# A change to a kernel

A Trainium2 kernel in Tile. Each change is traced through the code before it is run; then its result is given, and at the end why.

## The inputs

From the reference program:

~~~python
D_MODEL = 1024
BATCH = 1
SEQ = 256
DEPTH = 2
HEAD_DIM = 64
N_HEADS = D_MODEL // HEAD_DIM
N_KV_HEADS = 4
GROUP = N_HEADS // N_KV_HEADS
ROPE_THETA = 10000.0
RMS_EPS = 1e-6
NEG_INF = -1e30
POS_INF = 1e30
IDX_HEADS = 8
IDX_DIM = HEAD_DIM
DSA_TOPK = 256
DSA_Q_BLOCK = 128
CMP_LEN = 32
CMP_STRIDE = 16
CMP_HIDDEN = 256
SLC_LEN = 64
SLC_TOPN = 16
WINDOW = 512
NSA_Q_BLOCK = 64
N_NSA_BRANCH = 3
D_FF = 256 * ((8 * D_MODEL // 3 + 255) // 256)
N_EXPERTS = 8
TOP_K_EXPERTS = 2
D_FF_EXPERT = 7 * D_MODEL // 2
N_A_LAYERS = max(1, DEPTH // 2)
N_B_LAYERS = DEPTH - N_A_LAYERS
N_DENSE_LAYERS = (DEPTH + 1) // 2
N_MOE_LAYERS = DEPTH // 2
A_WIDTHS = (N_HEADS * HEAD_DIM, N_KV_HEADS * HEAD_DIM, N_KV_HEADS * HEAD_DIM, IDX_HEADS * IDX_DIM, IDX_DIM, IDX_HEADS)
A_IN = sum(A_WIDTHS)
B_IN = N_HEADS * HEAD_DIM + N_NSA_BRANCH * N_HEADS
KV_WIDTH = 2 * N_NSA_BRANCH * N_KV_HEADS * HEAD_DIM
kernel_name = 'yoco_dsa_nsa_adaln_moe_trunk'
F32 = jnp.float32
~~~

The reference program's inputs, by name, type and shape:

~~~text
x: float32 [1, 256, 1024]
c: float32 [1, 1024]
positions: int32 [1, 256]
attn_gain: float32 [2, 1024]
ffn_gain: float32 [2, 1024]
w_ada: float32 [2, 1024, 6144]
b_ada: float32 [2, 6144]
a_w_in: float32 [1, 1024, 2120]
a_w_out: float32 [1, 1024, 1024]
b_w_q: float32 [1, 1024, 1072]
b_w_out: float32 [1, 1024, 1024]
kv_gain: float32 [1024]
w_kv_ada: float32 [1024, 2048]
b_kv_ada: float32 [2048]
w_kv: float32 [1024, 1536]
cmp_pe_k: float32 [32, 64]
cmp_w1_k: float32 [2048, 256]
cmp_w2_k: float32 [256, 64]
cmp_pe_v: float32 [32, 64]
cmp_w1_v: float32 [2048, 256]
cmp_w2_v: float32 [256, 64]
ffn_w_gate: float32 [1, 1024, 2816]
ffn_w_up: float32 [1, 1024, 2816]
ffn_w_down: float32 [1, 2816, 1024]
moe_w_router: float32 [1, 1024, 8]
moe_w_gate: float32 [1, 8, 1024, 3584]
moe_w_up: float32 [1, 8, 1024, 3584]
moe_w_down: float32 [1, 8, 3584, 1024]
final_gain: float32 [1024]
~~~

## The kernel

This version passes the check below. Parts that the changes do not touch are left out, as marked.

~~~python
from contextlib import ExitStack
import numpy as np
import concourse.bass as bass
import concourse.tile as tile
from concourse import mybir
from concourse.masks import make_identity
from concourse._compat import with_exitstack
F32 = mybir.dt.float32
F32R = mybir.dt.float32r
BF16 = mybir.dt.bfloat16
I32 = mybir.dt.int32
U32 = mybir.dt.uint32
# ... lines 13 to 15 left out
PSUM = bass.MemoryType.PSUM
D = 1024
SEQ = 256
NT = 2
# ... lines 20 to 26 left out
DFF = 2816
NE = 8
# ... lines 29 to 39 left out
def trunk(ctx: ExitStack, tc: tile.TileContext, I, out, dbg=None):
    nc = tc.nc
    V, S, G, T = nc.vector, nc.scalar, nc.gpsimd, nc.tensor
# ... lines 43 to 47 left out
    small = ctx.enter_context(tc.tile_pool(name="small", bufs=3))
    psum = ctx.enter_context(tc.tile_pool(name="ps", bufs=1, space=PSUM))
    hlp = ctx.enter_context(tc.tile_pool(name="hl", bufs=2))
    rawp = ctx.enter_context(tc.tile_pool(name="raw", bufs=8))
    xrp = ctx.enter_context(tc.tile_pool(name="xr", bufs=1))
    phA = ctx.enter_context(ExitStack())
    hls = [hlp, phA.enter_context(tc.tile_pool(name="hl2", bufs=2))]
    vec = phA.enter_context(tc.tile_pool(name="vec", bufs=1))
    up = phA.enter_context(tc.tile_pool(name="up", bufs=1))
    stAda = ExitStack()
    adap = stAda.enter_context(tc.tile_pool(name="ada", bufs=1))
    once, ring = [], [lambda: rawp.tile([128, 2048], F32, name="raw")]
    def raw_tile():
        if once:
            return once.pop(0)()
        ring.append(ring.pop(0))
# ... lines 64 to 71 stand in the diff
    nc.sync.dma_start(ccol, I["c"].rearrange("o (p j) -> (o p) j", j=8))
    cact = const.tile([128, 8], F32, name="cact")
    S.activation(cact, ccol, AF.Silu)
    identF = const.tile([128, 128], F32, name="identF")
    make_identity(nc, identF)
    identB = const.tile([128, 128], BF16, name="identB")
    make_identity(nc, identB)
    onesF = const.tile([128, 128], F32, name="onesF")
    G.memset(onesF, 1.0)
    cz = const.tile([128, 8, 32], F32, name="cz")
    G.memset(cz, 0.0)
    V.tensor_copy(cz[:, :, 0], cact)
    halves = const.tile([128, 2], F32, name="halves")
# ... lines 85 to 107 left out
    tp = ps_tp()
    T.transpose(tp[:, 0:40], vrow, identF[:40, :40])
    gcol = const.tile([128, 40], F32, name="gcol")
    V.tensor_copy(gcol, tp[:, 0:40])
    tp = ps_tp()
    T.transpose(tp[:, 0:112], brow, identF[:112, :112])
    bcol = const.tile([128, 112], F32, name="bcol")
    V.tensor_copy(bcol, tp[:, 0:112])
    act, wait = [cact], []
    def zero_of(dep):
        zero = small.tile([128, 1], F32, name="hold", bufs=6)
        V.tensor_scalar(zero.bitcast(I32), dep.bitcast(I32), 0, None, op0=ALU.bitwise_and)
# ... lines 120 to 122 left out
    def hold_ada(dep):
        act[0] = small.tile([128, 8], F32, name="act", bufs=2)
        V.tensor_scalar(act[0], cact, zero_of(dep), None, op0=ALU.add)
    def ada(pool, w, col):
        acc = pool.tile([128, 1024], F32, name="acc", bufs=2)
        wv = w.rearrange("(p j) n -> p j n", j=8)
        for j0 in range(0, 8, 2):
            r = raw_tile().rearrange("p (j n) -> p j n", j=2)
            nc.sync.dma_start(r, wv[:, j0:j0 + 2, col:col + 1024])
            for j in range(2):
# ... lines 133 to 135 left out
                else:
                    V.scalar_tensor_tensor(acc, r[:, j], cj, acc, op0=ALU.mult, op1=ALU.add)
            yield acc
    def cols(acc, n):
        p = ps_tp()
# ... lines 141 to 143 left out
    def as_shift(dst, p, b0):
        V.tensor_tensor(dst, p, b0, op=ALU.add)
    def as_scale(dst, p, b0, g):
        V.scalar_tensor_tensor(dst, p, 1.0, b0, op0=ALU.add, op1=ALU.add)
        V.tensor_tensor(dst, dst, g, op=ALU.mult)
# ... lines 149 to 161 left out
    def to_rows(dst):
        def end(acc):
            for n in range(2):
                c = slice(n * 512, (n + 1) * 512)
                p = ps_tp()
                T.matmul(p, onesF, acc[:, c], start=True, stop=True)
                V.tensor_tensor(dst[:, c], dst[:, c], p, op=ALU.add)
        return end
    ada_jobs = []
    def ada_job(pool, w, col, end):
        def steps():
            for acc in ada(pool, w, col):
                yield
            end(acc)
        ada_jobs.append(steps())
    def fill(n=1):
        while n > 0 and ada_jobs:
# ... lines 179 to 181 left out
            except StopIteration:
                ada_jobs.pop(0)
    def ada_row(pool, w, col, end, bufs):
        wv = w.rearrange("(p j) n -> p j n", j=8)
        for n in range(2):
            p = ps_y()
            for j0 in (0, 4):
# ... lines 189 to 193 left out
                yield
# ... lines 195 to 197 left out
    def row_to_cols(dst, b0, gain=None):
        def end(row, n):
            ns = slice(n * 4, n * 4 + 4)
# ... lines 201 to 207 left out
    def row_to_rows(dst):
        def end(row, n):
            p = ps_tp()
            T.matmul(p, onesF, row, start=True, stop=True)
            c = slice(n * 512, (n + 1) * 512)
            V.tensor_tensor(dst[:, c], dst[:, c], p, op=ALU.add)
        return end
    def ada_pe(pool, w, col, end, bufs=2):
        ada_jobs.append(ada_row(pool, w, col, end, bufs))
# ... lines 217 to 221 left out
    stats = []
    def new_stats(after=None):
        zero = small.tile([128, 1], F32, name="zero", bufs=2)
        if after is None:
            G.memset(zero, 0.0)
        else:
            V.tensor_scalar(zero.bitcast(I32), after.bitcast(I32), 0, None, op0=ALU.bitwise_and)
        S.activation(zero, zero, AF.Sqrt)
        stats.append((small.tile([128, NT, 2], F32, name="ss", bufs=2), zero))
    def stat(t, n):
        ss, zero = stats[-1]
        junk = small.tile([128, 512], BF16, name="junk", bufs=1)
        S.activation(junk, h[:, t, n * 512:(n + 1) * 512], AF.Square, bias=zero, accum_out=ss[:, t, n:n + 1])
    def rstd(t, rs):
        ss = stats[-1][0]
        V.tensor_tensor(rs, ss[:, t, 0:1], ss[:, t, 1:2], op=ALU.add)
        V.tensor_scalar(rs, rs, 1.0 / D, EPS, op0=ALU.mult, op1=ALU.add)
        S.activation(rs, rs, AF.Sqrt)
        V.reciprocal(rs, rs)
    def rms(n=0, jobs=False):
        xr = xrp.tile([128, 2048], F32, name="xr").rearrange("p (t d) -> p t d", t=NT)
        res = []
        for t in range(NT):
            rs = small.tile([128, 1], F32, name="rs", bufs=4)
            rstd(t, rs)
            V.tensor_scalar(xr[:, t], h[:, t], rs, None, op0=ALU.mult)
            res.append(xr[:, t])
        if n:
            hold(*[(zero_of(rs), None)] * n)
        if jobs:
            hold_ada(rs)
        return res
    def split(hi, lo, src, zero=None, zhi=None):
# ... lines 255 to 260 left out
        else:
            V.scalar_tensor_tensor(lo, src, zero, hi.bitcast(F32), op0=ALU.add, op1=ALU.subtract)
    def new_u():
        return up.tile([128, 8, SEQ], F32R, name="uh"), up.tile([128, 8, SEQ], F32R, name="ul")
    def mod_T(xn, Ac, Bc, u=None, kks=range(4)):
        uh, ul = u or new_u()
        for kk in kks:
            p = ps_tp()
# ... lines 269 to 272 left out
            for i in range(2):
                k = kk * 2 + i
                pk = p[:, i * 256:(i + 1) * 256]
                u = small.tile([128, SEQ], F32, name="u", bufs=2)
                S.activation(uh[:, k], pk, AF.Identity, bias=Bc[:, k:k + 1], scale=Ac[:, k:k + 1])
                V.tensor_scalar(u, pk, Ac[:, k:k + 1], Bc[:, k:k + 1], op0=ALU.mult, op1=ALU.add)
                V.tensor_tensor(ul[:, k], u, uh[:, k].bitcast(F32), op=ALU.subtract)
        return uh, ul
    def stream(src, K, n, fills=0):
        sv = src.rearrange("(k p) n -> p k n", p=128)
        step = min(K, 4 if 256 < n < 512 else 2048 // n)
        for k in range(0, K, step):
# ... lines 285 to 288 left out
            yield k, kn, rv
    HLW = 1024
    def split_parts(rv, kk, n):
        step = max(1, HLW // n)
        for k in range(0, kk, step):
            kn = min(step, kk - k)
            hls.append(hls.pop(0))
            wh, wl = (hls[0].tile([128, HLW], F32R, name=x) for x in ("wh", "wl"))
            whv = wh[:, 0:kn * n].rearrange("p (k n) -> p k n", k=kn)
            wlv = wl[:, 0:kn * n].rearrange("p (k n) -> p k n", k=kn)
            split(whv, wlv, rv[:, k:k + kn], *(wait.pop(0) if wait else ()))
            for i in range(kn):
                yield k + i, whv[:, i], wlv[:, i]
    def parts(src, K, n, fills=0):
        for k0, kk, rv in stream(src, K, n, fills):
            for k, wh, wl in split_parts(rv, kk, n):
                yield k0 + k, wh, wl
    def mm3(dst, xh, xl, wh, wl, start, stop):
        T.matmul(dst, xh, wh, start=start, stop=False)
        T.matmul(dst, xl, wh, start=False, stop=False)
        T.matmul(dst, xh, wl, start=False, stop=stop)
    def proj(uh, ul, src, n, K=8, fills=0, tail=0):
        pt = [ps_mm() for _ in range(NT)]
        held = []
        for k, wh, wl in parts(src, K, n, fills):
            held.append((k, wh, wl))
            if k < K - tail or k == K - 1:
                for t in range(NT):
                    s = slice(t * 128, (t + 1) * 128)
# ... lines 318 to 321 left out
    def rope(ps, t, nh, dst, pool, dup=False, w=512):
# ... lines 323 to 328 left out
        if nh == 9:
            q, k = dst
            V.tensor_tensor(q.rearrange("p (n d) -> p n d", d=HD), t1[:, 0:8], t2[:, 0:8], op=ALU.add)
            V.tensor_tensor(k.rearrange("p (u d) -> p u d", u=2), t1[:, 8:9].to_broadcast([128, 2, HD]),
                            t2[:, 8:9].to_broadcast([128, 2, HD]), op=ALU.add)
        elif dup:
            V.tensor_tensor(dst.rearrange("p (n u d) -> p n u d", n=nh, u=2),
                            t1[:, :, None, :].to_broadcast([128, nh, 2, HD]),
                            t2[:, :, None, :].to_broadcast([128, nh, 2, HD]), op=ALU.add)
        else:
            V.tensor_tensor(dst.rearrange("p (n d) -> p n d", d=HD), t1, t2, op=ALU.add)
    def transposes(srcs):
        p = ps_tp()
        for i, s in enumerate(srcs):
            T.transpose(p[:, i * 128:(i + 1) * 128], s, identF)
        return p
    def residual(pt_of, gate, t, n):
        c = slice(n * 512, (n + 1) * 512)
        V.tensor_tensor(pt_of, pt_of, gate[:, c], op=ALU.mult)
        V.tensor_tensor(h[:, t, c], h[:, t, c], pt_of, op=ALU.add)
        stat(t, n)
    prowf = const.tile([2, 128], F32, name="prowf")
    V.tensor_copy(prowf, prow)
    tp = ps_tp()
    T.transpose(tp[:, 0:2], prowf, identF[:2, :2])
    pos = const.tile([128, 2], F32, name="pos")
    V.tensor_copy(pos, tp[:, 0:2])
# ... lines 356 to 368 left out
    V.tensor_scalar(red, red, MAGIC, None, op0=ALU.add)
    V.tensor_scalar(red, red, MAGIC, None, op0=ALU.subtract)
    for cst in (C1, C2, C3):
        V.scalar_tensor_tensor(ang, red, -cst, ang, op0=ALU.mult, op1=ALU.add)
# ... lines 373 to 376 left out
    V.tensor_scalar(red, red, -1.0, float(np.pi / 2), op0=ALU.mult, op1=ALU.add)
# ... lines 378 to 387 left out
    pts = [[ps_mm() for _ in range(NT)] for _ in IDXC]
    for q in range(2):
        p = ps_y()
        for j0 in range(0, 8, 2):
            r = raw_tile().rearrange("p (i j n) -> p i j n", i=2, j=2)
            for i in range(2):
                c0 = 1024 * (1 - i) + q * 512
                nc.sync.dma_start(r[:, i], wv0[:, j0:j0 + 2, c0:c0 + 512])
# ... lines 396 to 400 left out
            if q == 0 and j0 == 0:
                for t in range(NT):
                    nc.sync.dma_start(h[:, t], x_src[:, t])
                new_stats()
                for t in range(NT):
                    for n in range(2):
                        stat(t, n)
# ... lines 408 to 410 left out
        p = ps_tp()[:, 0:8].rearrange("p (k i) -> p k i", i=2)
        for k in range(4):
            T.matmul(p[:, k], srow[:, k * 128:(k + 1) * 128], halves, start=True, stop=True)
        ks = slice(q * 4, q * 4 + 4)
# ... lines 415 to 417 left out
        for (c0, n), pt in zip(IDXC, pts):
            src = w_in[q * 512:(q + 1) * 512, c0:c0 + n]
            for k, wh, wl in parts(src, 4, n):
                for t in range(NT):
                    s = slice(t * 128, (t + 1) * 128)
# ... lines 423 to 427 left out
    ap_ = stA.enter_context(tc.tile_pool(name="attA", bufs=1))
# ... lines 429 to 437 left out
    for t in range(NT):
        s = slice(t * 128, (t + 1) * 128)
# ... lines 440 to 450 left out
    for t in range(NT):
        nk = (t + 1) * 128
        sc = ap_.tile([128, SEQ], F32, name="sc", bufs=2)[:, 0:nk]
        for iq in range(2):
            pp = [ps_mm() for _ in range(2)]
            for j in range(2):
                for i in range(2):
                    hs = slice(i * 64, (i + 1) * 64)
                    T.matmul(pp[i][:, j * 256:j * 256 + nk], iqT[hs, iq * 2 + j, t * 128:(t + 1) * 128], ikT[hs, 0:nk],
                             start=True, stop=True)
            for i in range(2):
                rl = ap_.tile([128, 2, SEQ], F32, name="pe", bufs=2)
                S.activation(rl[:, :, 0:nk], pp[i].rearrange("p (j k) -> p j k", j=2)[:, :, 0:nk], AF.Relu)
                for j in range(2):
                    ih = (iq * 2 + j) * 2 + i
                    V.scalar_tensor_tensor(sc, rl[:, j, 0:nk], iw[:, t, ih:ih + 1],
                                           cb[:, 256 - nk:256] if ih == 0 else sc, op0=ALU.mult, op1=ALU.add)
        scs.append(sc)
# ... lines 469 to 476 left out
    for n in range(2):
# ... lines 478 to 484 left out
        V.tensor_tensor(selB[n], sc, cb[:, 128 - n * 128:256], op=ALU.add)
# ... lines 486 to 500 left out
    for t in range(NT):
        nk = (t + 1) * 128
        ts = slice(t * 128, (t + 1) * 128)
        for gg in range(2):
            po = ps_y()
            for g in (gg * 2, gg * 2 + 1):
                fill(1)
                pp = [ps_mm()[:, 0:2 * nk].rearrange("p (j k) -> p j k", j=2) for _ in range(2)]
                for j in range(2):
                    for i in range(2):
                        T.matmul(pp[i][:, j], identB, selB[t], start=True, stop=False)
                    for i in range(2):
                        hs = slice(i * 64, (i + 1) * 64)
                        T.matmul(pp[i][:, j], qT[hs, g * 2 + j, ts], kT[hs, g, 0:nk], start=False, stop=True)
                pT = []
                for i in range(2):
                    mx = small.tile([128, 2], F32, name="mx")
                    V.tensor_reduce(mx, pp[i], axis=AX.X, op=ALU.max, negate=True)
                    pe = ap_.tile([128, 2, SEQ], F32, name="pe", bufs=2)
                    sm = small.tile([128, 2], F32, name="sm")
                    for j in range(2):
                        S.activation(pe[:, j, 0:nk], pp[i][:, j], AF.Exp, bias=mx[:, j:j + 1], accum_out=sm[:, j:j + 1])
                    rs = small.tile([128, 2], F32, name="rs2")
# ... lines 524 to 527 left out
                    pT.append(ap_.tile([128, 584], F32, name="xi", bufs=4))
# ... lines 529 to 535 left out
            gs = slice(gg * 4, gg * 4 + 4)
# ... lines 537 to 549 left out
        sg = pool.tile([128, 512], F32, name="sg", bufs=sgb)
# ... lines 551 to 561 left out
    fp = stF.enter_context(tc.tile_pool(name="ffn", bufs=1))
# ... lines 563 to 577 left out
    def ffn_down(blocks, ht, last=False):
        c0 = blocks[0][0]
# ... lines 580 to 584 left out
        if not ff:
            ff.append(fp.tile([128, 2048], F32, name="ff").rearrange("p (t d) -> p t d", t=NT))
        for nn in range(2):
            c = slice(nn * 512, (nn + 1) * 512)
            py = [ps_y() for _ in range(NT)]
# ... lines 590 to 606 left out
    chunks = [(c, min(512, DFF - c)) for c in range(0, DFF, 512)]
    pend, ht = [], []
    for c0, n in chunks:
# ... lines 610 to 614 left out
        if len(pend) == 2:
            ffn_down(pend, ht)
            pend, ht = [], []
# ... lines 618 to 639 left out
    V.tensor_copy(wrb, p[:, 0:NE])
    V.tensor_tensor(wr, wr, Af1[:, :, None].to_broadcast([128, 8, NE]), op=ALU.mult)
# ... lines 642 to 649 left out
    for sfx in "kv":
        perow = cmp_.tile([16, 128], F32, name="perow", bufs=1)
        nc.sync.dma_start(perow, I["cmp_pe_" + sfx].rearrange("(j u) d -> j (u d)", u=2))
        p = ps_tp()
# ... lines 654 to 686 left out
    for kt, sfx in zip(KT2, "kv"):
        X = cmp_.tile([128, 16, NKV, NCMP], F32, name="X", bufs=2)
        pe_ = peT[sfx]
        for a in range(2):
            src = kt[:, :, 16 * a:16 * a + 240].rearrange("p g (n b u) -> p b g n u", n=15, b=8)
            for b in range(8):
                V.tensor_scalar(X[:, a * 8 + b], src[:, b, :, :, 0], pe_[:, a * 8 + b:a * 8 + b + 1], None, op0=ALU.add)
        Xs.append(X)
    ph = ps_mm()
    w1s = [stream(I["cmp_w1_" + sfx], 16, 256, fills=1) for sfx in "kv"]
    for pieces in zip(*w1s):
        j0, jn, _ = pieces[0]
        for j in range(j0, j0 + jn):
            for i, (X, (_, _, rv)) in enumerate(zip(Xs, pieces)):
# ... lines 701 to 703 left out
    hid = [hr[0:60], hr[64:124]]
# ... lines 705 to 708 left out
    for i, hr in enumerate(hid):
        p = ps_tp()
# ... lines 711 to 713 left out
        hd = cmp_.tile([128, 2, NKV, 32], F32, name="hid", bufs=2)
# ... lines 715 to 717 left out
        hidT.append(hd)
    p = ps_tp()
# ... lines 720 to 727 left out
    p = ps_tp()
# ... lines 729 to 734 left out
    for hi in range(4):
        rows = slice(hi * 32, hi * 32 + 32)
        V.tensor_copy(VCP[rows, :, hi // 2, (hi % 2) * 64:(hi % 2 + 1) * 64],
                      p[rows, 0:256].rearrange("p (g d) -> p g d", g=4))
# ... lines 739 to 742 left out
    sg = bp.tile([128, NT, NH, 3], F32, name="sgate")
# ... lines 744 to 753 left out
    def compressed(gg, t, ps):
        ts = slice(t * 128, (t + 1) * 128)
        rs_ = slice(gg * 4, gg * 4 + 4)
        pp = [ps()[:, 0:60].rearrange("p (r n) -> p r n", r=4) for _ in range(2)]
        for r in range(4):
            pr = gg * 4 + r
            for i in range(2):
                hs = slice(i * 64, (i + 1) * 64)
                T.matmul(pp[i][:, r], qT[hs, pr, ts], kcT[hs, pr // 2], start=True, stop=True)
        s = cp.tile([128, 2, 4, NCMP], F32, name="scmp", bufs=1)
        for i in range(2):
            V.tensor_tensor(s[:, i], pp[i], cbias[:, t, None, :].to_broadcast([128, 4, NCMP]), op=ALU.add)
        sv = s.rearrange("p i r n -> p (i r) n")
        mx = small.tile([128, 8], F32, name="mx16", bufs=2)
        V.tensor_reduce(mx, sv, axis=AX.X, op=ALU.max)
        V.tensor_tensor(sv, sv, mx[:, :, None].to_broadcast([128, 8, NCMP]), op=ALU.subtract)
        S.activation(sv, sv, AF.Exp)
        sm = small.tile([128, 8], F32, name="sm16", bufs=2)
        V.tensor_reduce(sm, sv, axis=AX.X, op=ALU.add)
        rs = small.tile([128, 8], F32, name="rs16", bufs=2)
        V.reciprocal(rs, sm)
        rsv = rs.rearrange("p (i r) -> p i r", i=2)
# ... lines 776 to 781 left out
        yield
        p = transposes([pc[:, g * 4:(g + 1) * 4].rearrange("p i n -> p (i n)") for g in range(2)])
        S.copy(pcT[:, gg * 2:gg * 2 + 2, ts], p[:, 0:256].rearrange("p (g q) -> p g q", g=2))
    for c0, n, nh in ((768, 304, 4), (0, 512, 8), (512, 256, 4)):
        pt = proj(uh, ul, w_q[:, c0:c0 + n], n, fills=1)
        for t in range(NT):
            if n == 304:
                gx = small.tile([128, 48], F32, name="gx")
                S.activation(gx, pt[t][:, 256:304], AF.Exp, scale=-1.0)
                V.tensor_scalar(gx, gx, 1.0, None, op0=ALU.add)
# ... lines 792 to 795 left out
            S.activation(qT[:, c0 // 128:c0 // 128 + nh // 2, t * 128:(t + 1) * 128],
                         p[:, 0:nh * HD].rearrange("p (i t) -> p i t", t=128), AF.Copy, scale=0.125)
        if c0 == 0:
            first = compressed(0, 0, ps_y)
            next(first)
    next(first, None)
# ... lines 802 to 804 left out
    for gg in range(2):
        for t in range(NT):
            nk = (t + 1) * 128
            kbs = t + 1
            ts = slice(t * 128, (t + 1) * 128)
            po = ps_y()
            cnext = iter(()) if gg and t else compressed(gg or t, 1 - t, ps_mm)
            for g in (gg * 2, gg * 2 + 1):
                next(cnext, None)
                pT = [cp.tile([128, 4, 2, 128], F32, name="pT", bufs=4) for _ in range(2)]
                for j in range(2):
                    pr = g * 2 + j
                    pp = [ps_mm()[:, 0:2 * nk].rearrange("p (b k) -> p b k", b=2) for _ in range(2)]
                    for i in range(2):
                        hs = slice(i * 64, (i + 1) * 64)
# ... lines 820 to 823 left out
                    for i in range(2):
                        hd = pr * 2 + i
                        mx = small.tile([128, 2], F32, name="mx")
                        V.tensor_reduce(mx, pp[i], axis=AX.X, op=ALU.max, negate=True)
                        pe = bp.tile([128, 512], F32, name=("rq", "t1")[i], bufs=2).rearrange("p (b k) -> p b k", b=2)
                        sm = small.tile([128, 2], F32, name="sm")
                        for b in range(2):
                            S.activation(pe[:, b, 0:nk], pp[i][:, b], AF.Exp, bias=mx[:, b:b + 1], accum_out=sm[:, b:b + 1])
                        rs = small.tile([128, 2], F32, name="rs2")
                        V.reciprocal(rs, sm)
                        V.tensor_tensor(rs, rs, sg[:, t, hd, 1:3], op=ALU.mult)
                        for b in range(2):
                            V.tensor_scalar(pe[:, b, 0:nk], pe[:, b, 0:nk], rs[:, b:b + 1], None, op0=ALU.mult)
# ... lines 837 to 849 left out
            gs = slice(gg * 4, gg * 4 + 4)
            S.copy(oh[:, gs, ts], pov)
            V.tensor_tensor(ol[:, gs, ts], pov, oh[:, gs, ts].bitcast(F32), op=ALU.subtract)
    stB.close()
    raw2 = ctx.enter_context(tc.tile_pool(name="raw2", bufs=3, side="right"))
    mq = ctx.enter_context(tc.tile_pool(name="moeq", bufs=1, side="right"))
    latep = ctx.enter_context(tc.tile_pool(name="late", bufs=1, side="right"))
# ... lines 857 to 867 left out
    rs = mq.tile([128, NT], F32, name="rsr")
    sel = mq.tile([128, NT, NE], F32, name="sel")
    gate = mq.tile([128, NT, NE], F32, name="egate")
    rk = mq.tile([128, NT, NE], F32, name="rk")
    lgp = [ps_y() for _ in range(NT)]
    pick2 = []
    def router(n):
        for t in range(NT):
            for k in range(n * 4, n * 4 + 4):
                T.matmul(lgp[t][:, 0:NE], hT[:, k, t * 128:(t + 1) * 128], wr[:, k], start=(k == 0), stop=(k == 7))
    def turned(t, n):
        ts = slice(t * 128, (t + 1) * 128)
        p = transposes([h[:, t, (n * 4 + i) * 128:(n * 4 + i + 1) * 128] for i in range(4)])
        (V.tensor_copy if t else S.copy)(hT[:, n * 4:n * 4 + 4, ts], p.rearrange("p (i q) -> p i q", i=4))
    def choose(t):
        lg = mq.tile([128, NE], F32, name="lg", bufs=2)
        V.scalar_tensor_tensor(lg, lgp[t][:, 0:NE], rs[:, t:t + 1], wrb, op0=ALU.mult, op1=ALU.add)
        if "lg" in dbg:
            nc.sync.dma_start(dbg["lg"][:, t], lg)
        m8 = small.tile([128, 8], F32, name="m8")
        V.max(m8, lg)
        ix = small.tile([128, 8], U32, name="ix")
        V.max_index(ix, m8, lg)
        ixf = small.tile([128, 2], F32, name="ixf")
        V.tensor_scalar(ixf, ix[:, 0:2], 1.0, None, op0=ALU.add)
        m0 = small.tile([128, NE], F32, name="m0")
        m1_ = small.tile([128, NE], F32, name="m1")
        V.tensor_scalar(m0, io[:, 0:NE], ixf[:, 0:1], None, op0=ALU.is_equal)
        V.tensor_scalar(m1_, io[:, 0:NE], ixf[:, 1:2], None, op0=ALU.is_equal)
        V.tensor_tensor(sel[:, t], m0, m1_, op=ALU.add)
        pick2.append((m8, m0, m1_))
        p = ps_tp()
        T.matmul(p[:, 0:NE], tri, sel[:, t], start=True, stop=(t == 0))
        if t == 1:
            T.matmul(p[:, 0:NE], onesF, sel[:, 0], start=False, stop=True)
        V.tensor_tensor(rk[:, t], p[:, 0:NE], sel[:, t], op=ALU.mult)
    new_stats(sm[:, 0:1])
    for n in range(2):
        pt = proj(oh, ol, I["b_w_out"][0][:, n * 512:(n + 1) * 512], 512, tail=4 * n)
        for t in range(NT):
            residual(pt[t], ga1, t, n)
            turned(t, n)
            if n == 1:
                rstd(t, rs[:, t:t + 1])
                S.activation(xh[:, t], h[:, t], AF.Copy, scale=rs[:, t:t + 1])
        router(n)
    first = zero_of(rs[:, 1:2])
    for t in range(NT):
        choose(t)
    hold((first, None), *[(zero_of(rk[:, 1, 0:1]), first)] * 7)
# ... lines 918 to 921 left out
    mp = ctx.enter_context(tc.tile_pool(name="moe", bufs=1))
    main, wide = ring[0], lambda: raw2.tile([128, 2048], F32, name="raw")
    more = lambda: raw4.tile([128, 2048], F32, name="raw")
    once[:] = [main] * 2 + [lambda: raw3.tile([128, 2048], F32, name="raw")] + [main] * 6 + [wide] * 3 \
        + [lambda: xrp.tile([128, 2048], F32, name="xr"), lambda: latep.tile([128, 2048], F32, name="late")] + [more] * 2
    ring[:] = [main] * 8 + [wide] * 3 + [more] * 2
    def gates(dep):
        zero = zero_of(dep)
        for t, (m8, m0, m1_) in enumerate(pick2):
            w = small.tile([128, 4], F32, name="w4")
            V.scalar_tensor_tensor(w[:, 0:1], m8[:, 1:2], zero, m8[:, 0:1], op0=ALU.add, op1=ALU.subtract)
            S.activation(w[:, 1:2], w[:, 0:1], AF.Exp)
            V.tensor_scalar(w[:, 0:1], w[:, 1:2], 1.0, None, op0=ALU.add)
# ... lines 935 to 937 left out
            V.scalar_tensor_tensor(gate[:, t], m1_, w[:, 3:4], m0, op0=ALU.mult, op1=ALU.add)
    SLOTS = [128] * 4 + [64] * 4
    ORDER = [0, 4, 1, 5, 2, 6, 3, 7]
    rkS = mq.tile([128, NT, NE], F32, name="rkS")
    gateS = mq.tile([128, NT, NE], F32, name="gateS")
    place, over = {0: 0}, []
    def rank():
        p = ps_tp()
        for t in range(NT):
            T.matmul(p[:, 0:NE], onesF, sel[:, t], start=(t == 0), stop=(t == 1))
        cnt = mp.tile([128, NE], F32, name="cnt", bufs=1)
        V.tensor_copy(cnt, p[:, 0:NE])
        key = mp.tile([128, NE], F32, name="key", bufs=1)
        V.scalar_tensor_tensor(key, cnt, 8.0, io[:, 0:NE], op0=ALU.mult, op1=ALU.subtract)
        V.tensor_scalar(key[:, 0:1], key[:, 0:1], 1e5, None, op0=ALU.add)
        k8 = mp.tile([128, 8], F32, name="k8", bufs=1)
        V.max(k8, key)
        ix = mq.tile([128, 8], U32, name="place")
        V.max_index(ix, k8, key)
        ixf = mp.tile([128, NE], F32, name="ixp", bufs=1)
        V.tensor_scalar(ixf, ix, 1.0, None, op0=ALU.add)
        one = mp.tile([128, NE, NE], F32, name="one", bufs=1)
        V.tensor_tensor(one, io[:, None, 0:NE].to_broadcast([128, NE, NE]),
                        ixf[:, :, None].to_broadcast([128, NE, NE]), op=ALU.is_equal)
        cS = mp.tile([128, NE], F32, name="cS", bufs=1)
        for dst, src in ((cS, cnt), *[(d[:, t], x[:, t]) for d, x in ((rkS, rk), (gateS, gate)) for t in range(NT)]):
            w = mp.tile([128, NE, NE], F32, name="byplace", bufs=1)
            V.tensor_tensor(w, one, src[:, None, :].to_broadcast([128, NE, NE]), op=ALU.mult)
            V.tensor_reduce(dst, w, axis=AX.X, op=ALU.add)
        mx = mp.tile([128, 2], F32, name="cmax", bufs=1)
        V.tensor_reduce(mx, cS.rearrange("p (u r) -> p u r", u=2), axis=AX.X, op=ALU.max)
        V.tensor_scalar(mx[:, 1:2], mx[:, 1:2], 64.0, mx[:, 0:1], op0=ALU.add, op1=ALU.max)
        cint = mq.tile([128, 1], I32, name="cint")
        V.tensor_copy(cint, mx[:, 1:2])
        over.append(cint)
        return ix.bitcast(I32)
    def count():
        return nc.values_load(over[0][0:1, 0:1], min_val=0, max_val=512,
                              skip_runtime_bounds_check_because="counts of 256 tokens")
    def expert_of(r, ix):
        if r not in place:
            place[r] = nc.values_load(ix[0:1, r:r + 1], engines=(mybir.EngineType.SP,), min_val=0, max_val=NE - 1,
                                      skip_runtime_bounds_check_because="an index among 8")
# ... lines 981 to 988 left out
    light_room, turn_of = [], [0, 0]
    def light_part(i):
        if not light_room:
            light_room.append(xrp.tile([128, 2048], F32, name="xr"))
            gfx = light_part(2)
            V.tensor_copy(gfx[0:64], gf1[0:64, 0:512])
            V.tensor_copy(gfx[64:128], gf1[64:128, 512:1024])
        return light_room[0][:, i * 512:(i + 1) * 512]
    def light_inputs():
        turn_of[0] += 1
        return light_part(turn_of[0] % 2).rearrange("p (k c) -> p k c", k=8)
    CHS = [(0, 2048), (2048, 1536)]
    hid_pool, late = [], []
    def pick(heavy, light, ranks, bases, got):
        P = mp.tile([128, NT, 256], F32, name="P", bufs=2)
        for t in range(NT):
            if heavy is not None:
                b = bases[heavy]
                V.tensor_scalar(P[:, t, 0:128], io[:, b:b + 128], ranks[:, t, heavy:heavy + 1], None, op0=ALU.is_equal)
            if light is not None:
                b = bases[light]
                V.tensor_scalar(P[:, t, 128:256].rearrange("p (u c) -> p u c", u=2),
                                io[:, None, b:b + 64].to_broadcast([128, 2, 64]), ranks[:, t, light:light + 1], None,
                                op0=ALU.is_equal)
        if heavy is not None:
            eh, el = heavy_inputs()
            got[heavy] = P[:, :, 0:128], (eh, el)
        if light is not None:
            ex = light_inputs()
            got[light] = P[:, :, 128:256], ex
        a, z = 0 if heavy is not None else 128, 128 if light is None else 192
        for kk in range(4):
            yield
            p = ps_tp()
            for i in range(2):
                k = kk * 2 + i
                for t in range(NT):
                    T.matmul(p[:, i * 256 + a:i * 256 + z], xh[:, t, k * 128:(k + 1) * 128], P[:, t, a:z],
                             start=(t == 0), stop=(t == 1))
            for i in range(2):
                k = kk * 2 + i
                c, b = Af1[:, k:k + 1], Bf1[:, k:k + 1]
                if heavy is not None:
                    u = small.tile([128, SEQ], F32, name="u", bufs=2)[:, 0:128]
# ... lines 1033 to 1035 left out
                    else:
                        V.tensor_scalar(u, pk, c, b, op0=ALU.mult, op1=ALU.add)
                    split(eh[:, k], el[:, k], u)
                if light is not None:
                    V.tensor_scalar(ex[:, k], p[:, i * 256 + 128:i * 256 + 192], c, b, op0=ALU.mult, op1=ALU.add)
    half_of = ["wl", "wh"]
    def split_512(src):
        half_of.append(half_of.pop(0))
        w = hlp.tile([128, HLW], F32R, name=half_of[0])
        split(w[:, 0:512], w[:, 512:1024], src, *(wait.pop(0) if wait else ()))
        return w[:, 0:512], w[:, 512:1024]
    def chunks_up(r, w, c0, n, got, box, between):
        heavy, hf = SLOTS[r] == 128, n // 2
        for k in range(8):
            raw = []
            def load(k=k, raw=raw):
                raw.append(raw_tile()[:, 0:n])
                nc.sync.dma_start(raw[0], weights(w, r)[:, c0:c0 + n].rearrange("(k p) n -> p k n", p=128)[:, k])
                if k == 0:
                    box[:] = []
            def prepare(c, load=load, raw=raw):
                if c == 0:
                    load()
                if heavy:
                    return split_512(raw[0][:, c:c + 512])
                return raw[0]
            def use(c, w_, k=k):
                x = got[r][1]
                if not box:
                    box.extend(ps_mm() for _ in range(n // 512 if heavy else 2))
                if heavy:
                    mm3(box[c // 512], x[0][:, k], x[1][:, k], w_[0], w_[1], k == 0, k == 7)
                else:
                    for q in range(0, hf, 512):
                        qn = min(512, hf - q)
                        for i in range(2):
                            T.matmul(box[q // 512][64 * i:64 * i + 64, 0:qn], x[:, k],
                                     w_[:, i * hf + q:i * hf + q + qn], start=(k == 0), stop=(k == 7))
                if c + 512 >= (n if heavy else 0) and k % 2 and between:
                    between.pop(0)()
            for c in range(0, n if heavy else 1, 512):
                yield (lambda c=c, prepare=prepare: prepare(c)), (lambda w_, c=c, use=use: use(c, w_))
    AHEAD = 2
    def run(work):
        work, queue, ready = iter(work), [], 0
        while True:
            while ready <= AHEAD:
                item = next(work, None)
                if item is None:
                    break
                prepare, use = item
                queue.append((use, prepare and prepare(), prepare is not None))
                ready += prepare is not None
            if not queue:
                return
# ... lines 1091 to 1099 stand in the diff
            T.transpose(p[:, t * 128:(t + 1) * 128], P[:, t], identF)
        S.copy(PT, p[:, 0:256].rearrange("p (t q) -> p t q", t=NT))
# ... lines 1102 to 1108 stand in the diff
        if not late:
            late.append(latep.tile([128, 2048], F32, name="late"))
        return late[0]
    def turns(r, n, sg, ht):
        heavy, NB = SLOTS[r] == 128, n // 256
        nb = 2 * NB if heavy else NB
        if heavy:
            ht.extend(hid_pool[0].tile([128, 16, 128], F32R, name=x) for x in ("th", "tl"))
        else:
            ht.append(hid_pool[0].tile([128, 16, 128], F32, name="lh", tag="th"))
        v = sg[:, 0:nb * 128].rearrange("s (i p j) -> s i j p", j=NB, p=128)
        def step(b0):
            bn = min(4, nb - b0)
            p = transposes([v[:, b // NB, b % NB] for b in range(b0, b0 + bn)])
            pv = p[:, 0:bn * 128].rearrange("p (i t) -> p i t", t=128)
            bs = slice(b0, b0 + bn)
            S.copy(ht[0][:, bs], pv)
# ... lines 1126 to 1132 stand in the diff
            def prepare(j, nn, j0=j0, raw=raw):
                if j + nn == 0:
                    src = weights("moe_w_down", r)[c0 + i * n // 2:c0 + (i + 1) * n // 2]
                    raw.append(raw_tile().rearrange("p (j n) -> p j n", j=2))
                    nc.sync.dma_start(raw[0], src.rearrange("(p j) n -> p j n", j=NB)[:, j0:j0 + 2])
                if not heavy:
                    return raw[0]
                return split_512(raw[0][:, j, nn * 512:(nn + 1) * 512])
# ... lines 1141 to 1147 stand in the diff
                    if heavy:
                        mm3(py[r][nn], tt[0][:, i * NB + b], tt[1][:, i * NB + b], *w_, a, z)
                        continue
                    for nn in range(2):
                        T.matmul(py[r][0][64 * nn:64 * nn + 64], tt[0][:, b, 64 * i:64 * i + 64],
# ... lines 1153 to 1159 stand in the diff
            rows = slice(64 * nn, 64 * nn + 64) if light else slice(0, 128)
            if not (light and nn):
                yh, yl = (late_room()[:, i * 512:(i + 1) * 512].bitcast(F32R) for i in range(2))
                V.scalar_tensor_tensor(py[nn], py[nn], gs, light_part(2) if light else gf1[:, c], op0=ALU.mult, op1=ALU.mult)
                split(yh, yl, py[nn])
            yield
            for t in range(NT):
                p = ps_tp()
# ... lines 1168 to 1175 stand in the diff
        for _ in steps:
            pass
        if first:
            gates(got[0][1][1][:, 7, 0:1])
# ... lines 1180 to 1199 stand in the diff
            return zero_of(split_[1][i][:, 0:1].bitcast(F32)) if len(split_) > 1 else None
        def gated_of(key, box, split_):
            r, c0, n = key
            zero = zero_after(split_, 0)
            if not hid_pool:
                st3.close()
                hid_pool.append(ctx.enter_context(tc.tile_pool(name="hid", bufs=1, side="right")))
            sg = sgs[key] = hid_pool[0].tile([128, 2048], F32, name="sg")
            hf = n if SLOTS[r] == 128 else n // 2
            for q, p in zip(range(0, hf, 512), box):
                qn = min(512, hf - q)
                if zero is None:
                    S.activation(sg[:, q:q + qn], p[:, 0:qn], AF.Silu)
                else:
                    S.activation(sg[:, q:q + qn], p[:, 0:qn], AF.Silu, bias=zero)
        def hidden_of(key, at_, box, split_):
            r, c0, n = key
            zero = zero_after(split_, 1)
            sg, hf = sgs[key], n if SLOTS[r] == 128 else n // 2
            for q, p in zip(range(0, hf, 512), box):
                qn = min(512, hf - q)
                s_ = sg[:, q:q + qn]
                if zero is None:
                    V.tensor_tensor(s_, s_, p[:, 0:qn], op=ALU.mult)
                else:
# ... lines 1225 to 1237 stand in the diff
        def plan():
            prev = None
# ... lines 1240 to 1287 stand in the diff
        'kv_gain', 'w_kv_ada', 'b_kv_ada', 'w_kv', 'cmp_pe_k', 'cmp_w1_k', 'cmp_w2_k', 'cmp_pe_v', 'cmp_w1_v',
        'cmp_w2_v', 'ffn_w_gate', 'ffn_w_up', 'ffn_w_down', 'moe_w_router', 'moe_w_gate', 'moe_w_up', 'moe_w_down',
        'final_gain']
def kernel(**inputs):
    import concourse.bacc as bacc
    from concourse.bass_utils import run_bass_kernel_spmd
    nc = bacc.Bacc("TRN2", target_bir_lowering=False, num_devices=1)
    arrays, aps = {}, {}
    for name in _INS + ["inv_freq"]:
        a = INV_FREQ if name == "inv_freq" else np.ascontiguousarray(inputs[name])
        arrays["in_" + name] = a
        aps[name] = nc.dram_tensor("in_" + name, a.shape, mybir.dt.from_np(a.dtype), kind="ExternalInput").ap()
# ... lines 1300 to 1304 left out
~~~

## The check

Each version is built for the chip and then run in the instruction-level simulator with its race detector on. The run must end, and the outputs must be finite and agree with the reference within bounds. A version can fail by a data race, a semaphore race, a deadlock, NaN or inf, wrong values, a read of memory that it has not written, or a refusal by the build. The simulator fills memory that was never written with NaN and refuses most reads of bytes that still belong to an earlier tile. Tile gives a tile its slot at its first write; tiles of one tag take their slots in the order in which the code first writes them, while other ready work may be reordered; a deadlock over slots is found when the kernel is built. The race detector takes semaphore waits and drains, with what follows from them, as order. Queue order serves between TensorE's matmuls and transposes, except in the row-tile case below; on another engine it does not order a compute instruction's write after an earlier compute instruction's read, whatever the distance. It also counts as data races, when nothing orders them, two engines on one PSUM bank and 32-partition quadrant, reads included; two matmuls from different row tiles of one tiling mode into one bank and quadrant; and two Pool instructions in which different Q7 cores both read or both write the same 16 partitions, the cores being counted from each operand's start partition. A wait on an engine's compute instruction covers its earlier compute instructions. Most reads of SBUF or PSUM bytes last written under another tensor's name are refused, padding included.

## Change 1, to the kernel above

~~~diff
--- before.py
+++ after.py
@@ -64,8 +64,12 @@
         return ring[-1]()
     def ps_mm():
         return psum.tile([128, 512], F32, name="mm", bufs=4)
+    tps = ["tp", "tq"]
     def ps_tp():
-        return psum.tile([128, 512], F32, name="tp", bufs=2)
+        tps.append(tps.pop(0))
+        return psum.tile([128, 512], F32, name=tps[-1], bufs=1)
+    def last_y():
+        return psum.tile([128, 512], F32, name=tps.pop(0), bufs=1)
     def ps_y():
         return psum.tile([128, 512], F32, name="y", bufs=2)
     ccol = const.tile([128, 8], F32, name="ccol")
@@ -1091,9 +1095,9 @@
             use, w_, counted = queue.pop(0)
             use(w_ if counted else [x for _, x, _ in queue if isinstance(x, tuple)])
             ready -= counted
-    def slots(r, P):
-        turn_of[1] = (turn_of[1] + 1) % 4
-        o = 1024 + 256 * turn_of[1]
+    def slots(r, P, last):
+        turn_of[1] = (turn_of[1] + 1) % 3
+        o = 1024 + 256 * (3 if last else turn_of[1])
         PT = late_room()[:, o:o + 256].bitcast(F32R).rearrange("p (t q) -> p t q", t=NT)
         p = ps_tp()
         for t in range(NT):
@@ -1102,7 +1106,7 @@
         p = ps_tp()
         for t in range(NT):
             T.matmul(p[:, 0:1], P[:, t], gateS[:, t, r:r + 1], start=(t == 0), stop=(t == 1))
-        gs = small.tile([128, 1], F32, name="gs", bufs=4)
+        gs = small.tile([128, 1], F32, name="gl" if last else "gs", bufs=1 if last else 4)
         V.tensor_copy(gs, p[:, 0:1])
         return PT, gs
     def late_room():
@@ -1126,7 +1130,7 @@
             if heavy:
                 V.tensor_tensor(ht[1][:, bs], pv, ht[0][:, bs].bitcast(F32), op=ALU.subtract)
         return [lambda b0=b0: step(b0) for b0 in range(0, nb, 4)]
-    def chunks_down(r, c0, n, i, ht, py):
+    def chunks_down(r, c0, n, i, ht, py, first):
         NB, heavy = n // 256, SLOTS[r] == 128
         for j0 in range(0, NB, 2):
             raw = []
@@ -1141,7 +1145,7 @@
             def use(j, nn, w_, j0=j0):
                 tt = ht[r, c0, n]
                 if c0 + i + j0 + j + nn == 0:
-                    py[r] = [ps_y() for _ in range(SLOTS[r] // 64)]
+                    py[r] = [last_y()] if first and r == ORDER[-1] else [ps_tp()] if r == ORDER[1] else [ps_y() for _ in range(SLOTS[r] // 64)]
                 for jj in (j,) if heavy else (0, 1):
                     b = j0 + jj
                     a, z = c0 + i + b == 0, c0 + n == DFFE and i == 1 and b == NB - 1
@@ -1153,7 +1157,7 @@
                                  w_[:, jj, nn * 512:(nn + 1) * 512], start=a, stop=z)
             for j, nn in ((0, 0), (0, 1), (1, 0), (1, 1)) if heavy else ((0, 0),):
                 yield (lambda j=j, nn=nn, prepare=prepare: prepare(j, nn)), (lambda w_, j=j, nn=nn, use=use: use(j, nn, w_))
-    def back(r, py, PT, gs, last):
+    def back(r, py, PT, gs):
         light = SLOTS[r] == 64
         for nn in range(2):
             c = slice(nn * 512, (nn + 1) * 512)
@@ -1168,8 +1172,6 @@
                 T.matmul(p, PT[rows, t], yh[rows], start=True, stop=False)
                 T.matmul(p, PT[rows, t], yl[rows], start=False, stop=True)
                 V.tensor_tensor(h[:, t, c], h[:, t, c], p, op=ALU.add)
-                if last:
-                    stat(t, nn)
     def experts(bases, first):
         got, at, py, ht = {}, {}, {}, {}
         steps = pick(0, None, rk if first else rkS, bases, got)
@@ -1180,20 +1182,21 @@
             ix = rank()
         between, deferred, nxt, sgs = [], [], [iter(())], {}
         def added(r):
-            last = r == ORDER[-1]
-            steps = back(r, py[r], *at[r], last)
-            if last:
+            if first and r == ORDER[-1]:
+                return
+            steps = back(r, py[r], *at[r])
+            if r == ORDER[-1]:
                 for _ in steps:
                     pass
                 return
             next(steps)
             (deferred if SLOTS[r] == 64 else between).extend([lambda: next(steps), lambda: next(steps, None)])
-        def begin(at_, r):
-            if at_ == 0:
+        def begin(at_, r, c0):
+            if at_ == 0 == c0:
                 nxt[0] = pick(None, ORDER[1], rkS, bases, got)
-            elif at_ % 2 and at_ + 1 < NE:
+            elif at_ % 2 and at_ + 1 < NE and (c0 > 0) == (at_ == 1):
                 nxt[0] = pick(ORDER[at_ + 1], ORDER[at_ + 2], rkS, bases, got)
-            if SLOTS[r] == 64:
+            if SLOTS[r] == 64 and c0 == 0:
                 between.extend(deferred)
                 deferred.clear()
         def zero_after(split_, i):
@@ -1225,13 +1228,15 @@
                     V.scalar_tensor_tensor(s_, s_, zero, p[:, 0:qn], op0=ALU.add, op1=ALU.mult)
             while between:
                 between.pop(0)()
-            for _ in range(2 if c0 else 3):
+            for _ in range(5 if at_ < 2 else 2 if c0 else 3):
                 next(nxt[0], None)
             if c0 == 0:
-                at[r] = slots(r, got[r][0])
+                at[r] = slots(r, got[r][0], first and r == ORDER[-1])
                 if first:
                     for q in ORDER[at_ + 1:at_ + 2]:
                         expert_of(q, ix)
+                    if at_ == 1:
+                        most.append(count())
         def turn(key):
             ht[key] = []
             between[0:0] = turns(key[0], key[2], sgs[key], ht[key])
@@ -1240,48 +1245,62 @@
             def half(i):
                 if prev is not None:
                     r, c0, n = prev
-                    yield from chunks_down(r, c0, n, i, ht, py)
+                    yield from chunks_down(r, c0, n, i, ht, py, first)
                     if i and c0 + n == DFFE:
                         yield None, lambda _, r=r: added(r)
-            for at_, r in enumerate(ORDER):
-                yield None, lambda _, at_=at_, r=r: begin(at_, r)
-                for c0, n in CHS:
-                    key, box = (r, c0, n), []
-                    yield from chunks_up(r, "moe_w_gate", c0, n, got, box, between)
-                    yield None, lambda z, key=key, box=box: gated_of(key, box, z)
-                    yield from half(0)
-                    box = []
-                    yield from chunks_up(r, "moe_w_up", c0, n, got, box, between)
-                    yield None, lambda z, key=key, at_=at_, box=box: hidden_of(key, at_, box, z)
-                    yield from half(1)
-                    prev = key
-                    yield None, lambda _, key=key: turn(key)
+            turns_ = [(0, CHS[0]), (1, CHS[0]), (0, CHS[1]), (1, CHS[1])] + [(i, c) for i in range(2, NE) for c in CHS]
+            for at_, (c0, n) in turns_:
+                r = ORDER[at_]
+                yield None, lambda _, at_=at_, r=r, c0=c0: begin(at_, r, c0)
+                key, box = (r, c0, n), []
+                yield from chunks_up(r, "moe_w_gate", c0, n, got, box, between)
+                yield None, lambda z, key=key, box=box: gated_of(key, box, z)
+                yield from half(0)
+                box = []
+                chunks = list(chunks_up(r, "moe_w_up", c0, n, got, box, between))
+                if first and at_ == 0 == c0:
+                    chunks[-AHEAD - 2:-AHEAD - 2] = [(None, lambda _: expert_of(ORDER[1], ix))]
+                yield from chunks
+                yield None, lambda z, key=key, at_=at_, box=box: hidden_of(key, at_, box, z)
+                yield from half(1)
+                prev = key
+                yield None, lambda _, key=key: turn(key)
             def end():
-                new_stats(sgs[prev][:, 0:1])
+                if first:
+                    new_stats(sgs[prev][:, 0:1])
                 while between:
                     between.pop(0)()
             yield None, lambda _: end()
             for i in range(2):
                 yield from half(i)
         run(plan())
-    experts([0] * NE, True)
-    most = count()
+        return py.get(ORDER[-1]), at[ORDER[-1]]
+    most = []
+    py, (PT, gs) = experts([0] * NE, True)
     rs = small.tile([128, NT], F32, name="rsf", bufs=1)
-    for t in range(NT):
-        rstd(t, rs[:, t:t + 1])
-    fgb = wide()[:, 0:1024]
+    room = wide()
+    fgb = room[:, 0:1024]
     ring[:] = [main]
     fg = I["final_gain"]
     nc.sync.dma_start(fgb, bass.AP(tensor=fg.tensor, offset=fg.offset, ap=[[0, 128], [1, D]]))
-    with tc.If(most > 128):
+    with tc.If(most[0] > 128):
         experts(SLOTS, False)
-        for t in range(NT):
-            rstd(t, rs[:, t:t + 1])
+    yo = room[:, 1024:1536]
+    V.scalar_tensor_tensor(yo, py[0], gs, light_part(2), op0=ALU.mult, op1=ALU.mult)
+    ss = stats[-1][0]
+    o_dst = out.rearrange("o (t p) d -> p (o t) d", p=128)
+    for t in range(NT):
+        for nn in range(2):
+            c, rows = slice(nn * 512, (nn + 1) * 512), slice(64 * nn, 64 * nn + 64)
+            p = ps_mm()
+            T.matmul(p, PT[rows, t].bitcast(F32), yo[rows], start=True, stop=True)
+            V.tensor_tensor(h[:, t, c], h[:, t, c], p, op=ALU.add)
+            stat(t, nn)
     dump("h3", h)
-    o_dst = out.rearrange("o (t p) d -> p (o t) d", p=128)
-    for n in range(2):
-        c = slice(n * 512, (n + 1) * 512)
-        for t in range(NT):
+    for t in range(NT):
+        rstd(t, rs[:, t:t + 1])
+        for nn in range(2):
+            c = slice(nn * 512, (nn + 1) * 512)
             V.scalar_tensor_tensor(h[:, t, c], h[:, t, c], rs[:, t:t + 1], fgb[:, c], op0=ALU.mult, op1=ALU.mult)
             nc.sync.dma_start(o_dst[:, t, c], h[:, t, c])
 _INS = ['x', 'c', 'positions', 'attn_gain', 'ffn_gain', 'w_ada', 'b_ada', 'a_w_in', 'a_w_out', 'b_w_q', 'b_w_out',
~~~

### Trace

1. The diff, hunk by hunk.
- `tps`, `ps_tp`, `last_y`: the PSUM tag `tp` (bufs=2) becomes two tags, `tp` and `tq`, with bufs=1 each. `last_y` pops a tag for good.
- `slots`: turns mod 3, with offset 1792 for the last expert; `gs` is named `gl`.
- `chunks_down`: `py[r]` comes from `last_y()`, `[ps_tp()]` (rank 1) or `ps_y()`.
- `back`: loses `stat`.
- `added`: returns early for the last expert of the first pass.
- `begin`: takes c0. `hidden_of`: 5 pick steps for at_<2, and `count()` at rank 1.
- `plan`: turns interleave as (0,0),(1,0),(0,2048),(1,2048), then ranks 2..7. `expert_of` is inserted early.
- `end`: `new_stats` only in the first pass. `experts` returns py and at.
- Tail: `yo`, the matmul back with PT as F32, then stat and rstd after the If.

2. PSUM banks. A [128, 512] F32 tile is 2048 bytes, one bank. mm 4 + y 2 + tp 1 + tq 1 = 8 banks, which is exactly what there is. No space refusal comes from here.

3. Does splitting the tag hurt the ordinary one-at-a-time uses? `tps.append(tps.pop(0))` followed by `name=tps[-1]` gives tp, tq, tp, tq. In `transposes`, `slots`, `pick` and `back` each tile is written and read before the next trip. Each of these waits only for reads of a tile two calls back, which depend on nothing later. They close.

4. Which trips create `py[ORDER[1]]`? ORDER[1] is 4, SLOTS[4] = 64, so it is light and one bank suffices. The creation test is `c0 + i + j0 + j + nn == 0`, so it happens in the first down use of key (4, 0, 2048) with i = 0. `half(0)` handles `prev`. At turn (0, 2048) prev is (4, 0, 2048), so the bank is taken after the gate part of that turn. Rank 0 meanwhile holds both y banks: its own down work began in turn (1, 0) and ends only after its second chunk. That explains why rank 1 does not take `ps_y`.

5. How long does rank 1 hold that bank? The stop flag is `z = c0 + n == DFFE and i == 1 and b == NB - 1`, with 2048 + 1536 = 3584 = 7·1024/2. It is reached when prev = (4, 2048, 1536), in `half(1)` of turn (2, 0). `added(4)` then builds `back`, whose V instruction reads `py[nn]`. Call the tag given to this tile X and the other Y. The release of X's only slot depends on all of those accesses.

6. Does any `ps_tp` call on X fall inside that span? `ps_tp` rotates regardless of the held tile, and `tps` is not shortened for it (only `last_y` does that). After the held tile takes X, the next call takes Y, the one after it X again. Within the span lie the `turn` of key (0, 2048, 1536) with nb = 2·6 = 12, hence 3 steps; `pick(ORDER[2], ORDER[3])` with 4 `ps_tp` calls, started by `(c0 > 0) == (at_ == 1)` at turn (1, 2048); and the `turn` of key (4, 2048, 1536). X is certainly asked for several times.

7. Could such a waiting tile simply be postponed until `py[4]` is released, as ready work may be reordered? That works only if nothing `py[4]` needs depends on it. So the last `turn` is the one to test. For key (4, 2048, 1536), NB = 6 and nb = 6, so `range(0, nb, 4)` gives b0 = 0 (blocks 0..3) and b0 = 4 (blocks 4, 5). Each step runs `p = transposes([...])`, one `ps_tp()` call, then `S.copy(ht[0][:, bs], pv)`.

8. Are those two calls consecutive? `turn` does `between[0:0] = turns(...)`, so the two steps sit at the front, ahead of what `added(0)` left in `between`. Turn (2, 0) is heavy, and its gate uses pop one entry at k = 1 and one at k = 3, when `c + 512 >= n and k % 2`. Between them only `mm3` matmuls and prepares run; the prepares call `raw_tile` and `split_512`, no `ps_tp`. So one step lands on X and the other on Y, whatever the parity.

9. The consequence. The down matmuls of key (4, 2048, 1536) read `tt[0][:, b, 64 * i:64 * i + 64]` for b = 0..5, hence both copies out of both transposed tiles. They accumulate into `py[4][0]`.
- The transpose on X waits for the slot held by `py[4]`.
- `py[4]` is released after its last matmul and the read in `back`.
- The last matmuls need `ht` filled from the transpose on X.
This is a closed cycle. The same would hold if an earlier X request, such as the heavy turn's, stood first in the queue: tiles of one tag are first written in code order, so the transpose could not overtake it.

10. Was the slot perhaps meant to come from a pool of two? With the old `bufs=2` under one tag, the other slot could have served the remaining calls. Here the names differ, so a request for X cannot use Y's slot. Nothing in the printed lines moves X out of rotation.

11. Remaining places, briefly. `last_y` shortens `tps` to one entry, after which `ps_tp` always uses the other tag; rank 7's accumulation holds no tag in rotation. That place closes.

12. `slots` for the last expert writes late room columns 1792..2047, and other turns use 1024..1791. `yh`, `yl` use 0..1023. The later pass leaves the kept PT alone, and `gl` is a tag of its own, so `gs` survives too.

13. In the tail, `yo` covers columns 1024..1535 of `room` and `fgb` covers 0..1023, so they are disjoint. `yo` is written on 128 partitions by V from one PSUM input and SBUF operands, before the matmuls read it. PT viewed as F32 pairs with F32 `yo`. `most` is filled at at_ == 1, c0 == 0 of the first pass, after `rank()`, so `most[0]` exists.

14. Weighing. The cycle of steps 6 to 9 does not depend on schedule, data or parity, and it arises in the first `experts` pass. No earlier refusal shows: the bank total fits and the new operands look legal. The forecast is that the scheduler runs out of ready work with the transpose waiting on the slot of `py[ORDER[1]]`, and a deadlock is reported at build.

Verdict before the run: it deadlocks (chance of passing: 4 in 100).

### Result

The version deadlocked.

~~~text
DeadlockException: Deadlock detected!
Tile P_9971 (needed by I-9972, InstTensorScalarPtr from kernel.py::1011) is waiting for a slot of tag 'P' (without tag= or offset=, a tile's tag is its name) of pool 'moe' (bufs=2); all of that tag's slots are held by P_6864, P_8328.
Tile tq_6682 (needed by I-6683, InstMatmult from kernel.py::347) is waiting for a slot of tag 'tq' (without tag= or offset=, a tile's tag is its name) of pool 'ps' (bufs=1); all of that tag's slots are held by tq_6434.
Tile tp_6915 (needed by I-6916, InstMatmult from kernel.py::1030) is waiting for a slot of tag 'tp' (without tag= or offset=, a tile's tag is its name) of pool 'ps' (bufs=1); all of that tag's slots are held by tp_6885.
Tile sg_6729 (needed by I-6730, InstActivation from kernel.py::1217) is waiting for a slot of tag 'sg' (without tag= or offset=, a tile's tag is its name) of pool 'hid' (bufs=1); all of that tag's slots are held by sg_6430.
Tile wh_6843 (needed by I-6844, InstTensorCopy from kernel.py::260) is waiting for a slot of tag 'wh' (without tag= or offset=, a tile's tag is its name) of pool 'hl' (bufs=2); all of that tag's slots are held by wh_6769, wh_6781.
Tile wl_6850 (needed by I-6851, InstTensorCopy from kernel.py::260) is waiting for a slot of tag 'wl' (without tag= or offset=, a tile's tag is its name) of pool 'hl' (bufs=2); all of that tag's slots are held by wl_6775, wl_6787.
Tile raw_7246 (needed by I-7247, InstDMACopy from kernel.py::1141) is waiting for a slot of tag 'raw' (without tag= or offset=, a tile's tag is its name) of pool 'raw' (bufs=8); all of that tag's slots are held by raw_6841, raw_6939, raw_6965, raw_6991, raw_7025, raw_7051, raw_7228, raw_7233.
If the tiles on a line above must be live at the same time, raise bufs= for their tag or give some of them another tag.
  line 1320, in kernel: with tile.TileContext(nc) as tc:
~~~

## Trying a fix

Steps 6 to 9 found this: `tq_6434` is `py[ORDER[1]]`, and `tq_6682`, from `transposes`, waits on it in rotation. Its tag must leave `tps` meanwhile. The second pass would repeat the slip on the one tag that rank 7 leaves, so there rank 1 needs `ps_y`, uninterleaved.

~~~diff
--- before.py
+++ after.py
@@ -1146,5 +1146,5 @@
                 tt = ht[r, c0, n]
                 if c0 + i + j0 + j + nn == 0:
-                    py[r] = [last_y()] if first and r == ORDER[-1] else [ps_tp()] if r == ORDER[1] else [ps_y() for _ in range(SLOTS[r] // 64)]
+                    py[r] = [last_y()] if first and r in (ORDER[1], ORDER[-1]) else [ps_y() for _ in range(SLOTS[r] // 64)]
                 for jj in (j,) if heavy else (0, 1):
                     b = j0 + jj
@@ -1191,4 +1191,6 @@
                 return
             next(steps)
+            if first and r == ORDER[1]:
+                tps[:] = ["tp", "tq"]
             (deferred if SLOTS[r] == 64 else between).extend([lambda: next(steps), lambda: next(steps, None)])
         def begin(at_, r, c0):
@@ -1250,4 +1252,6 @@
                         yield None, lambda _, r=r: added(r)
             turns_ = [(0, CHS[0]), (1, CHS[0]), (0, CHS[1]), (1, CHS[1])] + [(i, c) for i in range(2, NE) for c in CHS]
+            if not first:
+                turns_[1:3] = turns_[2:0:-1]
             for at_, (c0, n) in turns_:
                 r = ORDER[at_]
~~~

While rank 1 accumulates, helper tiles use the other tag; each is read before the next is written. The tag returns after `next(steps)`, past the last read of `py[4]`. In the second pass rank 0 frees both `y` banks before rank 1 asks. PSUM stays at 8 banks. The remaining risk is a fault in left-out lines or the new tail that the deadlock hid; it weighs moderately. Chance of passing: 79 in 100.

The patched version passed the check.

The run confirms that the build ends and the check passes with rank 1's tag out of `tps`; the patched version was not run on a chip. The patch cures the fault. It gives up the interleaved turns in the second pass, and helper tiles use one tag while rank 1 accumulates. No run tested the second-pass hunk alone, so its need is not proven. The printed lines show no other place to mend.

## Why change 1 failed

The deciding rule is that a tag's slot is freed only after all accessors of its tile, and a request cannot use another tag's slot. It comes from the message and Tile's slot rule. Before the change, `tp` had bufs=2 for short-lived tiles alone, the accumulators came from `ps_y`, and the plain `ORDER` loop freed rank 0's banks before rank 1 accumulated.

On a chip. The build stops while the instructions are being ordered, so no program exists and nothing reaches a chip.

The trace in hindsight. The forecast was right. Steps 4 to 6 decided it: `py[4]` holds a tag that stays in rotation.

Steps 7 to 9 prove a valid cycle through the transposes of (4, 2048, 1536). The message stops earlier, likely at the heavy key (0, 2048, 1536), closed through `sg` with bufs=1. Step 9 named the heavy turn as a possible earlier request but did not trace the `sg` link.

Step 11 closed `last_y` for rank 7 but left out the second pass. There `tps` has one entry and `[ps_tp()] if r == ORDER[1]` takes it, so every `ps_tp` tile asked for in its lifetime would wait (not run). The patched version takes rank 1's tile from `ps_y` in that pass.

The result settles that the eight-bank total did not stop the build first, and the patched version passes with that same total.

To carry over. When a long-lived accumulator is taken from a helper that rotates single-slot tags, list every later call of the helper inside its lifetime that returns its tag and check whether the accumulator's last use depends on one of them, also through other bufs=1 tags such as `sg`. Repeat the check for each pass that starts with fewer tags.
